# A change to a kernel

A Trainium2 kernel in Tile. Each change is traced through the code before it is run; then its result is given, and at the end why.

## The inputs

From the reference program:

~~~python
D_MODEL = 1024
BATCH = 1
SEQ = 1024
DEPTH = 1
N_META = 16
HEAD_DIM = 64
ATTN_HEADS = (D_MODEL // 2) // HEAD_DIM
KV_HEADS = 2
GQA_GROUP = ATTN_HEADS // KV_HEADS
ATTN_WIDTH = ATTN_HEADS * HEAD_DIM
KV_WIDTH = KV_HEADS * HEAD_DIM
LRU_WIDTH = D_MODEL // 2
LRU_BLOCKS = 8
LRU_BLOCK = LRU_WIDTH // LRU_BLOCKS
LRU_C = 8.0
CONV_WIDTH = 4
WINDOW = 128
BLOCK = 128
PAD = BLOCK - N_META
MIX_WIDTH = ATTN_WIDTH + LRU_WIDTH
IN_WIDTH = ATTN_WIDTH + 2 * KV_WIDTH + 2 * LRU_WIDTH
D_FF = 4 * D_MODEL
EPS = 1e-6
NEG = -1e30
kernel_name = "hymba_griffin_swa_sink_hybrid"
_drawn_inputs = setup_inputs
def setup_inputs(seed: int = 0) -> dict:
    key = jax.random.key(seed)
    ks = jax.random.split(key, 20)
    f32 = jnp.float32
    def nrm(k, shape, scale):
        return jax.random.normal(k, shape, f32) * scale
    u = jax.random.uniform(ks[10], (DEPTH, LRU_WIDTH), f32, 0.9, 0.999)
    a0 = u ** (1.0 / LRU_C)
    lru_lambda = jnp.log(a0) - jnp.log1p(-a0)
    return {
        "x": nrm(ks[0], (BATCH, SEQ, D_MODEL), 1.0),
        "meta_tokens": nrm(ks[1], (N_META, D_MODEL), 1.0),
        "g_pre_mix": 1.0 + nrm(ks[2], (DEPTH, D_MODEL), 0.05),
        "w_in": nrm(ks[3], (DEPTH, D_MODEL, IN_WIDTH), D_MODEL ** -0.5),
        "conv_w": nrm(ks[4], (DEPTH, CONV_WIDTH, LRU_WIDTH), CONV_WIDTH ** -0.5),
        "conv_b": nrm(ks[5], (DEPTH, LRU_WIDTH), 0.01),
        "w_a": nrm(ks[6], (DEPTH, LRU_BLOCKS, LRU_BLOCK, LRU_BLOCK), LRU_BLOCK ** -0.5),
        "b_a": nrm(ks[7], (DEPTH, LRU_WIDTH), 0.01),
        "w_x": nrm(ks[8], (DEPTH, LRU_BLOCKS, LRU_BLOCK, LRU_BLOCK), LRU_BLOCK ** -0.5),
        "b_x": nrm(ks[9], (DEPTH, LRU_WIDTH), 0.01),
        "lru_lambda": lru_lambda,
        "attn_sinks": nrm(ks[11], (DEPTH, ATTN_HEADS), 0.5),
        "w_out": nrm(ks[12], (DEPTH, MIX_WIDTH, D_MODEL), MIX_WIDTH ** -0.5),
        "g_post_mix": 1.0 + nrm(ks[13], (DEPTH, D_MODEL), 0.05),
        "g_pre_ffn": 1.0 + nrm(ks[14], (DEPTH, D_MODEL), 0.05),
        "w_ff1": nrm(ks[15], (DEPTH, D_MODEL, D_FF), D_MODEL ** -0.5),
        "w_ff2": nrm(ks[16], (DEPTH, D_FF, D_MODEL), D_FF ** -0.5),
        "g_post_ffn": 1.0 + nrm(ks[17], (DEPTH, D_MODEL), 0.05),
    }
def setup_inputs(seed=0):
    import zlib
    import numpy as np
    out = dict(_drawn_inputs(seed))
    spreads = {}
    factors = {'b_a': 33.567, 'b_x': 25.66, 'attn_sinks': 8.0}
    for name, (base, spread) in spreads.items():
        noise = np.random.default_rng([zlib.crc32(name.encode()), seed]).standard_normal(out[name].shape)
        drawn = base * np.exp(spread * noise) if base else spread * noise
        out[name] = __import__('jax').numpy.asarray(drawn.astype(out[name].dtype))
    for name, factor in factors.items():
        out[name] = (out[name] * factor).astype(out[name].dtype)
    return out
~~~

## The kernel

This version passes the check below.

~~~python
import math
from contextlib import ExitStack, contextmanager
import concourse.bass as bass
import concourse.tile as tile
from concourse import mybir
from concourse.masks import make_identity
from concourse._compat import with_exitstack
F32 = mybir.dt.float32
F32R = mybir.dt.float32r
AF = mybir.ActivationFunctionType
ALU = mybir.AluOpType
PSUM = bass.MemoryType.PSUM
DRAM = bass.MemoryType.DRAM
P = 128
D = 1024
KC = D // P
T = 1024
NMETA = 16
TT = T + NMETA
HD = 64
NPAIR = 4
NLRU = 4
DFF = 4096
NFF = DFF // P
EPS = 1e-6
NEG = -1e30
FILL_LAG = 1000
Q_COL, K_COL, V_COL, X_COL, Y_COL = 0, 512, 640, 768, 1280
@with_exitstack
def hybrid_layer(
    ctx: ExitStack,
    tc: tile.TileContext,
    x, meta_tokens, g_pre_mix, w_in, conv_w, conv_b, w_a, b_a, w_x, b_x,
    lru_lambda, attn_sinks, w_out, g_post_mix, g_pre_ffn, w_ff1, w_ff2,
    g_post_ffn, out,
):
    nc = tc.nc
    x, out = x[0], out[0]
    w_in, w_out, w_ff1, w_ff2 = w_in[0], w_out[0], w_ff1[0], w_ff2[0]
    const = ctx.enter_context(tc.tile_pool(name="const", bufs=1))
    small = ctx.enter_context(tc.tile_pool(name="small", bufs=4))
    slab = ctx.enter_context(tc.tile_pool(name="slab", bufs=1))
    ps = ctx.enter_context(tc.tile_pool(name="ps", bufs=2, space=PSUM))
    dpool = ctx.enter_context(tc.tile_pool(name="dpool", bufs=1, space=DRAM))
    bufs = {"raw": 2, "ws": 4, "a": 16, "b": 17, "c": 8, "d": 4, "e": 2}
    uid = [0]
    def slot(tag, shape, dt=F32):
        uid[0] += 1
        return slab.tile(shape, dt, tag=tag, name=f"{tag}{uid[0]}", bufs=bufs[tag])
    def pair(tag, shape):
        return slot(tag, shape, F32R), slot(tag, shape, F32R)
    def bank(tag, shape=(P, 512)):
        uid[0] += 1
        return ps.tile(list(shape), F32, tag=tag, name=f"ps_{tag}{uid[0]}")
    def f32(ap):
        return ap.bitcast(F32)
    @contextmanager
    def deferred(n):
        tc.cur_priority += n
        yield
        tc.cur_priority -= n
    last_lut = [None]
    def lut(*args, **kwargs):
        ins = nc.scalar.activation(*args, **kwargs).ins
        if last_lut[0] is not None:
            tc.add_manual_dep(
                ins, last_lut[0],
                mybir.DependencyInfo(
                    mybir.DependencyClass.NoSync, mybir.DependencyReason.DATA
                ),
                reason="lut",
            )
        last_lut[0] = ins.name
        return ins
    def split(hi, lo, src, eng=None):
        if eng is None:
            nc.scalar.copy(hi, src)
        else:
            eng.tensor_copy(hi, src)
        low = nc.vector.tensor_tensor(lo, src, f32(hi), op=ALU.subtract).ins
        mark[0] = low.name
        return low
    mark = [None]
    def behind(name, *inss):
        for ins in inss:
            tc.add_manual_dep(
                ins, name,
                mybir.DependencyInfo(
                    mybir.DependencyClass.NoSync, mybir.DependencyReason.DATA
                ),
                reason="order",
            )
    def split_scaled(hi, lo, src, scale):
        high = nc.scalar.activation(hi, src, AF.Copy, scale=scale).ins
        low = nc.vector.scalar_tensor_tensor(
            lo, src, scale, f32(hi), op0=ALU.mult, op1=ALU.subtract
        ).ins
        return high, low
    def mm3(dst, lhs, rhs, start, stop):
        (lh, ll), (rh, rl) = lhs, rhs
        nc.tensor.matmul(dst, lh, rh, start=start, stop=False, skip_group_check=True)
        nc.tensor.matmul(dst, lh, rl, start=False, stop=False, skip_group_check=True)
        last_mm[0] = nc.tensor.matmul(
            dst, ll, rh, start=False, stop=stop, skip_group_check=True
        ).ins.name
    last_mm = [None]
    ident = const.tile([P, P], F32, name="ident")
    make_identity(nc, ident)
    meta_t = slot("d", [NMETA, D])
    nc.sync.dma_start(meta_t, meta_tokens)
    xt = []
    def load_x(i):
        t_ = slot("c", [P, D])
        nc.sync.dma_start(t_, x[i * P : (i + 1) * P, :])
        xt.append(t_)
    load_x(0)
    load_x(1)
    g_r = slot("e", [16, P])
    nc.sync.dma_start(g_r[0:8, :], g_pre_mix.rearrange("o (k p) -> (o k) p", p=P))
    nc.sync.dma_start(g_r[8:16, :], g_pre_ffn.rearrange("o (k p) -> (o k) p", p=P))
    gcol = const.tile([P, 16], F32, name="gcol")
    pg = bank("o")
    nc.tensor.transpose(pg[:, :16], g_r, ident[:16, :16])
    nc.vector.tensor_copy(gcol, pg[:, :16])
    g_mix_col, g_ffn_col = gcol[:, 0:8], gcol[:, 8:16]
    half_pow = const.tile([P, 1], F32, name="half_pow")
    nc.gpsimd.memset(half_pow, -0.5)
    def rstd_of(ssq_parts, n=P):
        ms = small.tile([P, 1], F32, name="ms", tag="ms")
        if len(ssq_parts) == 1:
            nc.gpsimd.tensor_scalar(ms[:n], ssq_parts[0], EPS, None, op0=ALU.add)
        else:
            nc.vector.scalar_tensor_tensor(
                ms[:n], ssq_parts[0], EPS, ssq_parts[1], op0=ALU.add, op1=ALU.add
            )
        rs = small.tile([P, 1], F32, name="rs", tag="rs")
        last_pow[0] = nc.gpsimd.tensor_tensor(
            rs[:n], ms[:n], half_pow[:n], op=ALU.pow
        ).ins.name
        return rs[:n]
    last_pow = [None]
    eps_col = const.tile([P, 1], F32, name="eps_col")
    def load_root(ins):
        nc.gpsimd.memset(eps_col, EPS)
        root = small.tile([P, 1], F32, name="root", tag="root")
        behind(ins.name, lut(root, eps_col, AF.Sqrt))
    def root_rstd(ssq, bias, n=P):
        sd = small.tile([P, 1], F32, name="sd", tag="sd")
        lut(sd[:n], ssq, AF.Sqrt, bias=bias)
        rs = small.tile([P, 1], F32, name="rs", tag="rs")
        nc.vector.reciprocal(rs[:n], sd[:n])
        return rs[:n]
    def load_cols(cols, tag="ws"):
        raw = slot("raw", [P, KC, P])
        o = 0
        for c0, n in cols:
            w, lo = c0
            nc.sync.dma_start(
                raw[:, :, o : o + n],
                w[:, lo : lo + n].rearrange("(k p) c -> p k c", p=P),
            )
            o += n
        hi, lo_ = pair(tag, [P, KC, P])
        split(hi, lo_, raw)
        return hi, lo_
    def w_q(j):
        return load_cols(
            [((w_in, Q_COL + HD * j), HD), ((w_in, Q_COL + HD * (j + 4)), HD)]
        )
    def w_x_chunk(c):
        return load_cols([((w_in, X_COL + P * c), P)])
    def w_y_chunk(c):
        return load_cols([((w_in, Y_COL + P * c), P)])
    u = [pair("a", [P, TT]) for _ in range(KC)]
    RMS_SC = 1.0 / math.sqrt(D)
    def norm_rows(src, n, link=False):
        xn = slot("d", [P, D])
        ssq = small.tile([P, 1], F32, name="ssq", tag="ssq")
        ins = nc.scalar.activation(
            xn[:n], src, AF.Square, scale=RMS_SC, accum_out=ssq[:n]
        ).ins
        if link:
            chained(0, ins)
        rs = rstd_of([ssq[:n]], n)
        ins = nc.vector.tensor_scalar(xn[:n], src, rs, None, op0=ALU.mult).ins
        if link:
            chained(1, ins)
        return xn
    def project(w, pieces, sink):
        wh, wl = w
        for t0, n in pieces:
            acc = bank("acc")
            for kc in range(KC):
                uh, ul = u[kc]
                mm3(
                    acc[:, :n], (wh[:, kc, :], wl[:, kc, :]),
                    (uh[:, t0 : t0 + n], ul[:, t0 : t0 + n]),
                    kc == 0, kc == KC - 1,
                )
            sink(acc[:, :n], t0, n)
    def part(acc, w, piece, k, last=2):
        t0, n = piece
        for kc in range(KC):
            last_mm[0] = nc.tensor.matmul(
                acc[:, :n], w[k // 2][:, kc, :], u[kc][k % 2][:, t0 : t0 + n],
                start=k == 0 and kc == 0, stop=k == last and kc == KC - 1,
                skip_group_check=True,
            ).ins.name
    ALL = [(0, 272), (272, 256), (528, 256), (784, 256)]
    REAL2 = [(16, 512), (528, 512)]
    kx = pair("b", [P, T])
    HALF = (slice(0, HD), slice(HD, P))
    zero = slot("ws", [P, 256])
    nc.vector.memset(zero, 0.0)
    km = const.tile([P, 2, P], F32R, name="km")
    vm = const.tile([P, 2, P], F32R, name="vm")
    nc.vector.tensor_copy(km.rearrange("p a b -> p (a b)"), zero)
    flip = [0]
    def normed(b):
        rows = [(meta_t, NMETA)] if b == 0 else []
        rows += [(xt[2 * b], P), (xt[2 * b + 1], P)]
        return [(norm_rows(s[:m], m), m) for s, m in rows]
    last = [None, None]
    def chained(e, ins):
        if last[e] is not None:
            behind(last[e], ins)
        last[e] = ins.name
    def high_w(raw, tag="ws"):
        hi, lo = pair(tag, [P, KC, P])
        chained(0, nc.scalar.copy(hi, raw).ins)
        return hi, lo
    def low_w(w, raw):
        chained(1, nc.vector.tensor_tensor(w[1], raw, f32(w[0]), op=ALU.subtract).ins)
    def transposed(b, xn, after=None):
        t0, n = ALL[b]
        for kc in range(KC):
            flip[0] += 1
            pt = bank(("pt", "o", "s")[flip[0] % 3])
            o = 0
            for s, m in xn:
                ins = nc.tensor.transpose(
                    pt[:, o : o + m], s[:m, kc * P : (kc + 1) * P], ident[:m, :m]
                )
                if after:
                    behind(after, ins.ins)
                o += m
            uh, ul = u[kc]
            high = split_scaled(
                uh[:, t0 : t0 + n], ul[:, t0 : t0 + n], pt[:, :n],
                g_mix_col[:, kc : kc + 1],
            )
            if b == 0:
                chained(0, high[0])
                chained(1, high[1])
    def fetch(cols, tag="raw"):
        raw = slot(tag, [P, KC, P])
        o = 0
        for lo, n in cols:
            nc.sync.dma_start(
                raw[:, :, o : o + n],
                w_in[:, lo : lo + n].rearrange("(k p) c -> p k c", p=P),
            )
            o += n
        return raw
    def split_w(raw, tag="ws"):
        hi, lo_ = pair(tag, [P, KC, P])
        split(hi, lo_, raw)
        return hi, lo_
    xn = normed(0)
    rk = fetch([(K_COL, P)])
    rv = fetch([(V_COL, P)])
    rq = fetch([(Q_COL, HD), (Q_COL + 4 * HD, HD)], "e")
    load_x(2)
    load_x(3)
    rx = fetch([(X_COL, P)], "e")
    for i in range(4, 8):
        load_x(i)
    wk = high_w(rk, "b")
    transposed(0, xn)
    low_w(wk, rk)
    wv = high_w(rv, "b")
    low_w(wv, rv)
    wq = high_w(rq)
    low_w(wq, rq)
    nsink = const.tile([P, 8], F32, name="nsink")
    nc.sync.dma_start(nsink, attn_sinks[0].partition_broadcast(P))
    prm_r = slot("d", [8, 512])
    nc.sync.dma_start(prm_r[0:4, :], conv_w[0])
    for i, src in ((4, conv_b), (7, lru_lambda)):
        nc.sync.dma_start(prm_r[i : i + 1, :], src)
    for i, src in enumerate((b_a, b_x)):
        for s in range(2):
            nc.sync.dma_start(
                prm_r[5 + s : 6 + s, :].rearrange("o (c t k) -> t o c k", t=2, k=HD)[i],
                src.rearrange("o (c t k) -> t o c k", t=2, k=HD)[s],
            )
    vk = [slot("b", [P, 8, P], F32R) for _ in range(2)]
    vt = slot("c", [P, TT])
    def sink_k(acc, t0, n):
        o = NMETA if t0 == 0 else 0
        c = slice(t0 + o - NMETA, t0 - NMETA + n)
        parts = [(kx[0][:, c], kx[1][:, c], acc[:, o:])]
        if o:
            mk = slice(P - NMETA, P)
            parts.append((km[:, 0, mk], km[:, 1, mk], acc[:, :NMETA]))
        for e in range(2):
            for hi, lo, src in parts:
                if e == 0:
                    ins = nc.scalar.copy(hi, src).ins
                else:
                    ins = nc.vector.tensor_tensor(lo, src, f32(hi), op=ALU.subtract).ins
                if o:
                    chained(e, ins)
    def sink_v(acc, t0, n):
        ins = nc.scalar.copy(vt[:, t0 : t0 + n], acc).ins
        if t0 == 0:
            chained(0, ins)
    def new_q():
        q = pair("b", [P, T])
        def sink_q(acc, t0, n):
            c = slice(t0 - NMETA, t0 - NMETA + n)
            split_scaled(q[0][:, c], q[1][:, c], acc, -(HD ** -0.5))
        return q, sink_q
    def new_x(tag="d"):
        xr = slot(tag, [P, TT])
        def sink_x(acc, t0, n):
            nc.scalar.copy(xr[:, t0 : t0 + n], acc)
        return xr, sink_x
    done = [None, None]
    q0, sink_q0 = new_q()
    xr0, sink_x0 = new_x("c")
    for b in range(4):
        if b:
            transposed(b, xn if b == 1 else normed(b), done[b])
        piece = ALL[b]
        if b == 0:
            acc = [bank("acc"), bank("acc")]
            for a, w in zip(acc, (wk, wv)):
                part(a, w, piece, 0)
                part(a, w, piece, 1)
            xn = [(norm_rows(xt[2], P, True), P)]
            part(acc[0], wk, piece, 2)
            sink_k(acc[0][:, : piece[1]], *piece)
            xn.append((norm_rows(xt[3], P, True), P))
            part(acc[1], wv, piece, 2)
            sink_v(acc[1][:, : piece[1]], *piece)
            wx = high_w(rx)
            low_w(wx, rx)
            for w, (t0, n), sink in ((wq, (16, 256), sink_q0), (wx, piece, sink_x0)):
                acc = bank("acc")
                for k in range(3):
                    part(acc, w, (t0, n), k)
                sink(acc[:, :n], t0, n)
            done.append(last_mm[0])
            continue
        project(wk, [piece], sink_k)
        project(wv, [piece], sink_v)
        project(wq, [piece], sink_q0)
        project(wx, [piece], sink_x0)
        done.append(last_mm[0])
    prm = const.tile([P, NLRU, 8], F32, name="prm")
    pp = bank("o")
    for c in range(NLRU):
        nc.tensor.transpose(
            pp[:, c * 8 : (c + 1) * 8], prm_r[:, c * P : (c + 1) * P], ident[:8, :8]
        )
    nc.vector.tensor_copy(prm.rearrange("p a b -> p (a b)"), pp[:, :32])
    nc.vector.tensor_scalar(nsink, nsink, -1.0, None, op0=ALU.mult)
    above = const.tile([P, P], F32, name="above")
    nc.gpsimd.memset(above, 1.0)
    nc.gpsimd.affine_select(
        out=above, in_=above, pattern=[[1, P]], compare_op=ALU.is_gt, fill=0.0, base=0,
        channel_multiplier=-1,
    )
    above_i = above.bitcast(mybir.dt.int32)
    far = const.tile([P, P - NMETA], F32, name="far")
    nc.gpsimd.memset(far, -NEG)
    lam = prm[:, :, 7]
    sm = [const.tile([P, NLRU], F32, name=f"sm{i}") for i in range(5)]
    base_e = const.tile([P, NLRU], F32, name="base_e")
    nc.vector.memset(base_e, math.e)
    nabs, ee, sv, s2, acc4 = sm
    nc.vector.scalar_tensor_tensor(nabs, lam, -1.0, lam, op0=ALU.mult, op1=ALU.min)
    nc.gpsimd.tensor_tensor(ee, base_e, nabs, op=ALU.pow)
    nc.vector.tensor_scalar(sv, ee, 2.0, None, op0=ALU.add)
    nc.vector.reciprocal(sv, sv)
    nc.vector.tensor_tensor(sv, sv, ee, op=ALU.mult)
    nc.vector.tensor_tensor(s2, sv, sv, op=ALU.mult)
    nc.vector.tensor_scalar(acc4, s2, 1.0 / 15, 1.0 / 13, op0=ALU.mult, op1=ALU.add)
    for k in (11, 9, 7, 5, 3, 1):
        nc.vector.tensor_tensor(acc4, acc4, s2, op=ALU.mult)
        nc.vector.tensor_scalar(acc4, acc4, 1.0 / k, None, op0=ALU.add)
    nc.vector.tensor_tensor(acc4, acc4, sv, op=ALU.mult)
    nc.vector.tensor_scalar(sv, lam, -1.0, 0.0, op0=ALU.mult, op1=ALU.max)
    nc.vector.scalar_tensor_tensor(sv, acc4, 2.0, sv, op0=ALU.mult, op1=ALU.add)
    m8sp = const.tile([P, NLRU], F32, name="m8sp")
    m4sp = const.tile([P, NLRU], F32, name="m4sp")
    nc.vector.tensor_scalar(m8sp, sv, -8.0, None, op0=ALU.mult)
    nc.vector.tensor_scalar(m4sp, sv, -4.0, None, op0=ALU.mult)
    def put_v(dst, src):
        for h in range(2):
            hi, lo = dst[h][..., HALF[h]], dst[h][..., HALF[1 - h]]
            split(hi, lo, src[..., HALF[h]])
    vmt = const.tile([P, P], F32, name="vmt")
    nc.gpsimd.memset(vmt, 0.0)
    nc.gpsimd.tensor_copy(vmt[:, P - NMETA :], vt[:, :NMETA])
    pv = bank("o")
    nc.tensor.transpose(pv[:, :P], vmt, ident)
    put_v([vm[:, 0, :], vm[:, 1, :]], pv[:, :P])
    for b in range(2):
        pv = bank("pt", (P, 4, P))
        for i in range(4):
            o = NMETA + (4 * b + i) * P
            nc.tensor.transpose(pv[:, i, :], vt[:, o : o + P], ident)
        put_v([vk[0][:, 4 * b : 4 * b + 4, :], vk[1][:, 4 * b : 4 * b + 4, :]], pv)
    at = [[None] * 4 for _ in range(2)]
    def at_pair(cp):
        for half in range(2):
            at[half][cp] = pair("b", [P, 2, 512])
    def scores(j, half, q):
        sn = slot("c", [P, 2, 4, P + 1])
        negm = small.tile([P, 2, 4], F32, name="negm", tag="negm")
        den = small.tile([P, 2, 4], F32, name="den", tag="den")
        rden = small.tile([P, 2, 4], F32, name="rden", tag="rden")
        for h in range(2):
            nc.gpsimd.tensor_copy(
                sn[:, h, :, P], nsink[:, j + 4 * h : j + 4 * h + 1].to_broadcast([P, 4])
            )
        for bp in range(2):
            sp_ = [bank("s", (P, 2, 256)) for _ in range(2)]
            for i in range(2):
                b = 4 * half + 2 * bp + i
                cq = slice(b * P, (b + 1) * P)
                if b == 0:
                    cols = [(slice(0, P), km, None), (slice(P, 256), kx, slice(0, P))]
                else:
                    cols = [(slice(0, 256), kx, slice((b - 1) * P, (b + 1) * P))]
                for dst, k_, c in cols:
                    for n, (x0, x1) in enumerate(((0, 0), (0, 1), (1, 0))):
                        for h in range(2):
                            r = HALF[h]
                            key = km[r, x1, :] if k_ is km else kx[x1][r, c]
                            nc.tensor.matmul(
                                sp_[h][:, i, dst], q[x0][r, cq], key, start=n == 0,
                                stop=n == 2, skip_group_check=True,
                            )
            for h in range(2):
                s_ = sn[:, h, 2 * bp : 2 * bp + 2, 0:P]
                nc.scalar.copy(s_, sp_[h][:, :, P:256])
                nc.vector.copy_predicated(
                    s_, above_i.rearrange("p (a b) -> p a b", a=1).to_broadcast([P, 2, P]),
                    sp_[h][:, :, 0:P],
                )
                if half == 0 and bp == 0:
                    w = slice(0, P - NMETA)
                    nc.vector.copy_predicated(sn[:, h, 0, w], above_i[:, w], far)
        for h in range(2):
            nc.vector.tensor_reduce(
                negm[:, h, :], sn[:, h], axis=mybir.AxisListType.X, op=ALU.min
            )
            for k in range(4):
                lut(
                    sn[:, h, k, :], sn[:, h, k, :], AF.Exp, scale=-1.0,
                    bias=negm[:, h, k : k + 1], accum_out=den[:, h, k : k + 1],
                )
            nc.vector.reciprocal(rden[:, h, :], den[:, h, :])
            nc.vector.tensor_tensor(
                sn[:, h, :, 0:P], sn[:, h, :, 0:P],
                rden[:, h, :].to_broadcast([P, 4, P]), op=ALU.mult,
            )
        return sn
    def attend(j, half, sn):
        flat = sn.rearrange("p a b c -> p (a b c)")
        pp = []
        for h in range(2):
            ph, pl = (slot("c", [P, 4, 2, P], F32R) for _ in range(2))
            pt = bank("pt")
            for i in range(4):
                nc.tensor.transpose(pt[:, i * P : (i + 1) * P], sn[:, h, i, 0:P], ident)
            pt = pt.rearrange("p (a b) -> p a b", a=4)
            split(ph[:, :, 0], pl[:, :, 0], pt)
            for p_ in (ph, pl):
                for s, g, op in ((1, 1, ALU.is_ge), (0, -1, ALU.is_gt)):
                    nc.gpsimd.affine_select(
                        out=p_[:, :, s], in_=f32(p_[:, :, 0]), pattern=[[0, 4], [g, P]],
                        compare_op=op, fill=0.0, base=0, channel_multiplier=-g,
                    )
            pp.append([t_.rearrange("p a b c -> p (a b c)") for t_ in (ph, pl)])
        for h in range(2):
            po = bank("o")
            def av(kb, oc, n, pc, first, last):
                v = vm[:, h, :] if kb == 0 else vk[h][:, kb - 1, :]
                for k, p_ in enumerate(pp[h]):
                    nc.tensor.matmul(
                        po[:, oc : oc + n], v, p_[:, pc : pc + n],
                        start=first and k == 0, stop=last and k == 1,
                        skip_group_check=True,
                    )
            kb0 = 4 * half
            av(kb0, 0, P, 0, True, False)
            for i in range(3):
                av(kb0 + 1 + i, i * P, 256, P + 256 * i, False, False)
            av(kb0 + 4, 3 * P, P, 7 * P, False, True)
            r, o = HALF[h], HALF[1 - h]
            whole = flat[r, 0:512]
            nc.scalar.copy(whole, po[o, :])
            nc.vector.tensor_tensor(whole, po[r, :], whole, op=ALU.add)
        ah, al = at[half][j // 2]
        split(ah[:, j % 2, :], al[:, j % 2, :], flat[:, 0:512])
    xc = [None] * NLRU
    def conv(c, xr, tag="d"):
        y = slot(tag, [P, TT])
        nc.vector.tensor_scalar(
            y, xr, prm[:, c, 3:4], prm[:, c, 4:5], op0=ALU.mult, op1=ALU.add
        )
        for k in (2, 1, 0):
            s = 3 - k
            nc.vector.scalar_tensor_tensor(
                y[:, s:], xr[:, : TT - s], prm[:, c, k : k + 1], y[:, s:],
                op0=ALU.mult, op1=ALU.add,
            )
        xc[c] = y
    ys = [None] * NLRU
    def fill_q(j):
        def run(w):
            q, sink = new_q()
            project(w, REAL2, sink)
            qs[j] = q
        return run
    def fill_x(c):
        def run(w):
            xr, sink = new_x()
            project(w, ALL, sink)
            conv(c, xr, "b" if c == 3 else "d")
        return run
    def fill_y(c):
        def run(w):
            y = slot("b" if c == 1 else "d", [P, T])
            def sink(acc, t0, n):
                nc.vector.tensor_copy(y[:, t0 - NMETA : t0 - NMETA + n], acc)
            project(w, REAL2, sink)
            ys[c] = y
        return run
    qs = [q0] + [None] * 3
    conv(0, xr0)
    fills = []
    for kind, j in (("q", 1), ("x", 1), ("q", 2), ("x", 2), ("q", 3), ("x", 3)):
        if kind == "q":
            fills.append((lambda j=j: w_q(j), fill_q(j)))
        else:
            fills.append((lambda j=j: w_x_chunk(j), fill_x(j)))
    for c in range(NLRU):
        fills.append((lambda c=c: w_y_chunk(c), fill_y(c)))
    loaded = [fills[0][0]()]
    def next_fill():
        i = len(loaded) - 1
        if i + 1 < len(fills):
            loaded.append(fills[i + 1][0]())
        else:
            loaded.append(None)
        fills[i][1](loaded[i])
    prev = None
    for j in range(NPAIR):
        for half in range(2):
            if j % 2 == 0 and half == 0:
                at_pair(j // 2)
            gate_after = last_lut[0]
            sn = scores(j, half, qs[j])
            if True:
                with deferred(FILL_LAG):
                    next_fill()
            if prev is not None:
                attend(*prev)
            prev = (j, half, sn)
    attend(*prev)
    graw = slot("e", [P, NLRU, P])
    for i, w in enumerate((w_a, w_x)):
        for s in range(2):
            nc.sync.dma_start(
                graw[HALF[s], :, HD * i : HD * i + HD],
                w[0, s::2].rearrange("n c d -> c n d"),
            )
    gw = slot("e", [P, 2, NLRU, P], F32R)
    behind(gate_after, nc.scalar.copy(gw[:, 0], graw).ins)
    nc.vector.tensor_tensor(gw[:, 1], graw, f32(gw[:, 0]), op=ALU.subtract)
    rg = [None] * NLRU
    def gates(c):
        ch, cl = pair("b", [P, TT])
        split(ch, cl, xc[c])
        z = [slot("c", [P, TT]) for _ in range(2)]
        for t0, n in ((0, 348), (348, 348), (696, 344)):
            acc = []
            for s in range(2):
                flip[0] += 1
                acc.append(bank(("s", "pt", "o")[flip[0] % 3]))
            for k, (a, b) in enumerate(((0, ch), (0, cl), (1, ch))):
                for s in range(2):
                    nc.tensor.matmul(
                        acc[s][:, :n], gw[HALF[s], a, c, :], b[HALF[s], t0 : t0 + n],
                        start=k == 0, stop=k == 2, skip_group_check=True,
                    )
            for s in range(2):
                lut(
                    z[s][:, t0 : t0 + n], acc[s][:, :n], AF.Sigmoid,
                    bias=prm[:, c, 5 + s : 6 + s],
                )
        gi = f32(ch)
        for s in range(2):
            nc.gpsimd.dma_start(gi[HALF[s]], z[s][HALF[1]])
        nc.gpsimd.dma_start(z[0][HALF[1]], z[1][HALF[0]])
        rg[c] = *z, gi
    def scaled_x(c):
        nc.vector.tensor_tensor(rg[c][1], rg[c][2], xc[c], op=ALU.mult)
    av = [None] * NLRU
    def decay(c):
        r = rg[c][0]
        av[c] = slot("b", [P, TT])
        lut(av[c], r, AF.Exp, scale=m8sp[:, c : c + 1])
        lut(r, r, AF.Tanh, scale=m4sp[:, c : c + 1])
    def recur(c):
        r, gi, _ = rg[c]
        lut(r, r, AF.Sqrt, scale=-1.0)
        nc.vector.scalar_tensor_tensor(r, av[c], 1.0, r, op0=ALU.add, op1=ALU.mult)
        nc.vector.tensor_tensor(gi, gi, r, op=ALU.mult)
        nc.vector.tensor_tensor_scan(r, av[c], gi, 0.0, op0=ALU.mult, op1=ALU.add)
    def rec_out(c, half, eng=None):
        o = 512 * half
        y, h = ys[c][:, o : o + 512], rg[c][0]
        nc.vector.tensor_tensor(y, y, h[:, NMETA + o : NMETA + o + 512], op=ALU.mult)
        ah, al = at[half][2 + c // 2]
        split(ah[:, c % 2, :], al[:, c % 2, :], y, eng)
    wo_raw = [None] * KC
    def load_wo(kc, tag):
        raw = slot(tag, [P, D])
        if kc < 4:
            nc.sync.dma_start(raw[0:HD, :], w_out[HD * kc : HD * kc + HD, :])
            o = HD * (kc + 4)
            nc.sync.dma_start(raw[HD:P, :], w_out[o : o + HD, :])
        else:
            nc.sync.dma_start(raw, w_out[P * kc : P * kc + P, :])
        wo_raw[kc] = raw
    wo = [None] * KC
    def split_wo(kc, tag, eng=None):
        wo[kc] = pair(tag, [P, D])
        split(wo[kc][0], wo[kc][1], wo_raw[kc], eng)
    for c in range(NLRU):
        gates(c)
        if c:
            scaled_x(c - 1)
    scaled_x(NLRU - 1)
    for _ in range(2):
        next_fill()
    for cs in ((0, 1), (2, 3)):
        for c in cs:
            decay(c)
        for c in cs:
            recur(c)
        if cs[0] == 0:
            load_wo(0, "raw")
            load_wo(1, "raw")
            load_wo(2, "d")
            load_wo(3, "raw")
            split_wo(0, "ws", nc.vector)
            for kc in range(1, 4):
                split_wo(kc, "a")
        at[0][2 + cs[0] // 2] = pair("b", [P, 2, 512])
        for c in cs:
            for half in range(2):
                y = ys[c][:, 512 * half : 512 * half + 512]
                lut(y, y, AF.Gelu_apprx_tanh)
        for c in cs:
            rec_out(c, 0, nc.vector if c == 1 else None)
        for kc in range(4 + cs[0], 6 + cs[0]):
            load_wo(kc, ("d", "raw")[kc % 2])
            split_wo(kc, "a")
    for cp in (2, 3):
        at[1][cp] = pair("b", [P, 2, 512])
    for c in range(NLRU):
        rec_out(c, 1)
    gmix_b = slot("e", [P, D])
    nc.scalar.dma_start(gmix_b, g_post_mix[0].partition_broadcast(P))
    t4_dram = dpool.tile([P, 2, 4, 512], F32, name="t4_dram")
    u2f = [[None] * 4 for _ in range(2)]
    def out_mm(t, po, kcs):
        half, o = t // 4, (t % 4) * P
        s = slice(o, o + P)
        for n in range(2):
            c = slice(512 * n, 512 * n + 512)
            for kc in kcs:
                ah, al = at[half][kc // 2]
                mm3(
                    po[n], (ah[:, kc % 2, s], al[:, kc % 2, s]),
                    (wo[kc][0][:, c], wo[kc][1][:, c]), kc == 0, kc == KC - 1,
                )
    def out_banks(t):
        tag = ("pt", "o", "acc", "s", "pt", "acc", "s", "pt")[t]
        return [bank(tag), bank(tag)]
    def out_norm(t, po):
        xr = slot("d", [P, D])
        nc.sync.dma_start(xr, x[t * P : (t + 1) * P, :])
        h = slot("raw", [P, D])
        ssq = [small.tile([P, 1], F32, name=f"sq{n}", tag=f"sq{n}") for n in range(2)]
        for n in range(2):
            c = slice(512 * n, 512 * n + 512)
            nc.scalar.activation(
                h[:, c], po[n], AF.Square, scale=RMS_SC, accum_out=ssq[n]
            )
        rs = rstd_of(ssq)
        for n in range(2):
            c = slice(512 * n, 512 * n + 512)
            nc.vector.scalar_tensor_tensor(
                h[:, c], po[n], rs, gmix_b[:, c], op0=ALU.mult, op1=ALU.mult
            )
        nc.vector.tensor_tensor(h, h, xr, op=ALU.add)
        nc.sync.dma_start(out[t * P : (t + 1) * P, :], h)
        ssq2 = small.tile([P, 1], F32, name="ssq", tag="ssq")
        nc.scalar.activation(xr, h, AF.Square, scale=RMS_SC, accum_out=ssq2)
        rs2 = rstd_of([ssq2])
        nc.vector.tensor_scalar(xr, h, rs2, None, op0=ALU.mult)
        return xr
    def u2_tiles(t, xn):
        half = t // 4
        if u2f[half][0] is None:
            u2f[half] = [slot("c", [P, 2, 512]) for _ in range(4)]
        o = (t % 4) * P
        for k4 in range(0, KC, 4):
            pt = bank("o", (P, 4, P))
            for i in range(4):
                kc = k4 + i
                nc.tensor.transpose(pt[:, i, :], xn[:, kc * P : (kc + 1) * P], ident)
            for i in range(0, 4, 2):
                kc = k4 + i
                dst = u2f[half][kc // 2]
                if k4:
                    nc.vector.tensor_tensor(
                        dst[:, :, o : o + P], pt[:, i : i + 2, :],
                        g_ffn_col[:, kc : kc + 2].to_broadcast([P, 2, P]), op=ALU.mult,
                    )
                    continue
                for n in range(2):
                    nc.scalar.activation(
                        dst[:, n, o : o + P], pt[:, i + n, :], AF.Copy,
                        scale=g_ffn_col[:, kc + n : kc + n + 1],
                    )
    w1v = w_ff1.rearrange("(b k p) c -> b p k c", b=2, p=P)
    def w1_load(dst, b, p, a0, a1):
        c0 = 256 * p
        nc.sync.dma_start(dst, w1v[b][:, :, c0 + P * a0 : c0 + P * a1])
    def combine(dst, x0, x1, op):
        return nc.vector.tensor_tensor(dst, x0, x1, op=op).ins
    def operand(tiles):
        pairs = []
        for t_ in tiles:
            hi, lo = pair("b", [P, 2, 512])
            split(hi, lo, t_)
            pairs.append((hi, lo))
        return pairs
    def product(acc, w, op, first):
        wh, wl = w
        for kc in range(4):
            hh, ll = op[kc // 2]
            mm3(
                acc, (wh[:, kc, :], wl[:, kc, :]), (hh[:, kc % 2, :], ll[:, kc % 2, :]),
                first and kc == 0, kc == 3,
            )
    LO, HI = slice(0, P), slice(P, 2 * P)
    s_dram = dpool.tile([16, P, 4, 256], F32, name="s_dram")
    def prep_a(p, late=None):
        r0 = slot("raw", [P, 4, 256])
        w1_load(r0, 0, p, 0, 2)
        r1 = slot("a" if 2 <= p < 6 else "d", [P, 4, 256])
        w1_load(r1, 1, p, 0, 2)
        a11, a21, a12, a22 = r0[:, :, LO], r0[:, :, HI], r1[:, :, LO], r1[:, :, HI]
        sums = [
            combine(a22, a21, a22, ALU.add), combine(a21, a11, a21, ALU.subtract)
        ]
        if late:
            behind(late, *sums)
        hi, lo = pair("ws", [P, 4, 256])
        if p in a11_early:
            split(hi[:, :, HI], lo[:, :, HI], a21)
            first = a11_early[p]
        else:
            split(hi, lo, r0)
            first = hi[:, :, LO], lo[:, :, LO]
        combine(a11, a22, a11, ALU.subtract)
        hl = slot("e", [P, 2, 4, P], F32R)
        split(hl[:, 0], hl[:, 1], a11)
        combine(a12, a12, a11, ALU.subtract)
        nc.gpsimd.dma_start(s_dram[p], r1)
        return first, (hl[:, 0], hl[:, 1]), (hi[:, :, HI], lo[:, :, HI])
    def early(b, p0, hl):
        raw = slot("raw", [P, 2, 4, P])
        for k in range(2):
            w1_load(raw[:, k], b, p0 + k, 0, 1)
        split(*hl, raw)
        return {p0 + k: (hl[0][:, k], hl[1][:, k]) for k in range(2)}
    a11_early, a12_early = {}, {}
    def fetch_b(p):
        r1 = slot(("e", "raw")[p % 2], [P, 4, 256])
        nc.sync.dma_start(r1, s_dram[p])
        return r1
    def prep_b(p):
        hi, lo = pair("ws", [P, 4, 256])
        split(hi, lo, raw_b.pop(p))
        return (hi[:, :, HI], lo[:, :, HI]), (hi[:, :, LO], lo[:, :, LO])
    def fetch_c(p):
        r1 = slot(("e", "raw")[third.index(p) % 2], [P, 4, 256])
        w1_load(r1, 1, p, 0, 2)
        return r1
    def prep_c(p):
        r1 = raw_c.pop(p)
        hi, lo = pair("ws", [P, 4, 256])
        split(hi, lo, r1)
        return (hi[:, :, LO], lo[:, :, LO]), (hi[:, :, HI], lo[:, :, HI])
    fb = {k: [None] * 8 for k in ("11", "12", "21", "22")}
    FTAG = {
        "11": ["d", "b", "d", "b", "c", "b", "b", "b"],
        "12": ["a"] * 8, "21": ["a"] * 8, "22": ["c"] * 7 + ["d"],
    }
    def block(k, p):
        q = p // 2
        if fb[k][q] is None:
            fb[k][q] = slot(FTAG[k][q], [P, 2, 512])
        return fb[k][q][:, p % 2, :]
    def activate(k, q):
        t_ = fb[k][q]
        nc.scalar.activation(t_, t_, AF.Relu)
        return nc.scalar.activation(t_, t_, AF.Square).ins
    pos = [out_banks(t) for t in range(4)]
    for t in range(4):
        out_mm(t, pos[t], range(4))
    for t in range(4):
        out_mm(t, pos[t], range(4, 6))
    xns = {}
    wa, ya = {}, {}
    ESH = [P, 2, 4, P]
    def p1(p, w):
        ya[p] = bank(("acc", "s")[p // 2 % 2])
        product(ya[p], w, b11, True)
        nc.scalar.copy(block("11", p), ya[p])
    def p2(p, w):
        y2 = bank("pt")
        product(y2, w, b21, True)
        nc.vector.tensor_tensor(block("11", p), y2, block("11", p), op=ALU.add)
    for t in range(8):
        po = pos[t] if t < 4 else out_banks(t)
        out_mm(t, po, range(6 if t < 4 else 0, KC))
        for t_ in {4: (0,), 5: (2,), 6: (4,), 7: (5,)}.get(t, ()):
            u2_tiles(t_, xns[t_])
        xns[t] = out_norm(t, po)
        for t_ in {4: (1,), 5: (3,), 7: (6,)}.get(t, ()):
            u2_tiles(t_, xns[t_])
        if t == 4:
            a11_early.update(early(0, 0, pair("a", ESH)))
        if t == 5:
            b11 = operand(u2f[0][0:2])
            a12_early.update(early(1, 0, pair("ws", ESH)))
        if t == 6:
            b21 = operand(u2f[0][2:4])
            hl = slot("b", ESH, F32R), slot("e", ESH, F32R)
            a11_early.update(early(0, 2, hl))
    for p in range(2):
        p1(p, a11_early[p])
    for p in range(2):
        p2(p, a12_early[p])
    t3 = [slot("a", [P, 2, 512]) for _ in range(2)]
    t2 = [slot("a", [P, 2, 512]) for _ in range(2)]
    ot2 = [pair("b", [P, 2, 512]) for _ in range(2)]
    def t_sums(c):
        for i in range(2):
            combine(t3[i][:, :, c], u2f[1][2 + i][:, :, c], u2f[1][i][:, :, c], ALU.subtract)
            combine(t2[i][:, :, c], t3[i][:, :, c], u2f[0][i][:, :, c], ALU.add)
            hi, lo = ot2[i]
            split(hi[:, :, c], lo[:, :, c], t2[i][:, :, c])
    t_sums(slice(0, 3 * P))
    wa[0] = prep_a(0)
    u2_tiles(7, xns[7])
    t_sums(slice(3 * P, 4 * P))
    urgent = mark[0]
    for p in range(2, 4):
        p1(p, a11_early[p])
    a12_early.update(early(1, 2, pair("a", ESH)))
    for p in range(2, 4):
        p2(p, a12_early[p])
    ot3 = [pair("b", [P, 2, 512]) for _ in range(2)]
    for i in range(2):
        behind(urgent, split(*ot3[i], t3[i]))
    wa[1] = prep_a(1, urgent)
    def t_rest(k):
        i = k % 2
        if k < 2:
            behind(mark[0], combine(u2f[1][i], u2f[1][i], u2f[0][i], ALU.subtract))
        elif k < 4:
            behind(mark[0], combine(t2[i], u2f[0][2 + i], t2[i], ALU.subtract))
        else:
            hl = pair("a", [P, 2, 512])
            late = mark[0]
            behind(late, split(*hl, t2[i]))
            for n in range(2):
                nc.sync.dma_start(t4_dram[:, n, 2 * i : 2 * i + 2, :], f32(hl[n]))
    raw_b, raw_c = {}, {}
    for p in range(16):
        if p + 2 < 16:
            wa[p + 2] = prep_a(p + 2, None if p else urgent)
        if p >= 13:
            raw_b[p - 13] = fetch_b(p - 13)
        product(ya[p], wa[p][1], ot2, False)
        nc.scalar.copy(block("12", p), ya[p])
        if 4 <= p + 2 < 16:
            p1(p + 2, wa[p + 2][0])
        product(ya[p], wa[p][2], ot3, False)
        nc.scalar.copy(block("21", p), ya[p])
        if 3 <= p < 9:
            t_rest(p - 3)
        if p == 14:
            ot1 = operand(u2f[1][0:2])
    third = [4, 5, 0, 6, 1, 7, 2, 8, 3] + list(range(9, 16))
    wb = {0: prep_b(0)}
    ob22 = operand(u2f[1][2:4])
    yb = {}
    def p5(p):
        yb[p] = bank(("pt", "o")[p % 2])
        product(yb[p], wb[p][0], ot1, True)
        nc.vector.tensor_tensor(block("22", p), yb[p], block("21", p), op=ALU.add)
    p5(0)
    for p in range(16):
        if p + 3 < 16:
            raw_b[p + 3] = fetch_b(p + 3)
        elif p > 13:
            raw_c[third[p - 14]] = fetch_c(third[p - 14])
        if p + 1 < 16:
            wb[p + 1] = prep_b(p + 1)
            p5(p + 1)
        if p == 15:
            wc = {third[0]: prep_c(third[0])}
        product(yb[p], wb[p][1], ob22, False)
        nc.vector.tensor_tensor(block("12", p), yb[p], block("12", p), op=ALU.add)
        if p % 2:
            activate("22", p // 2)
            squared = activate("12", p // 2)
        if p == 2:
            ob21 = operand(u2f[0][2:4])
    ot4 = [pair("b", [P, 2, 512]) for _ in range(2)]
    for n in range(2):
        for i in range(2):
            nc.sync.dma_start(f32(ot4[i][n]), t4_dram[:, n, 2 * i : 2 * i + 2, :])
    def product_by_parts(acc, w, op):
        for k, (a, b) in enumerate(((0, 0), (1, 0), (0, 1))):
            for kc in range(4):
                nc.tensor.matmul(
                    acc, w[a][:, kc, :], op[kc // 2][b][:, kc % 2, :],
                    start=k == 0 and kc == 0, stop=k == 2 and kc == 3,
                    skip_group_check=True,
                )
    w2v = w_ff2.rearrange("(q s a p) (b c) -> q a b p s c", s=2, a=2, p=P, b=2)
    ADD, SUB = ALU.add, ALU.subtract
    PLAN = [
        (("12", "22", ADD), ((0, 0),), (("1", 0, 1.0), ("1", 1, -1.0))),
        (("12", "11", SUB), ((0, 0), (0, 1), ADD), (("1", 1, 1.0),)),
        (("11", "22", ADD), ((0, 0), (1, 1), ADD), (("0", 0, 1.0), ("1", 1, 1.0))),
        (("11",), ((0, 1), (1, 1), SUB), (("0", 1, 1.0), ("1", 1, 1.0))),
        (("22",), ((1, 0), (0, 0), SUB), (("0", 0, 1.0), ("1", 0, 1.0))),
        (("11", "21", ADD), ((1, 1),), (("0", 0, -1.0), ("0", 1, 1.0))),
        (("21", "22", SUB), ((1, 0), (1, 1), ADD), (("0", 0, 1.0),)),
    ]
    LASTW = [
        ("b", None), ("e", "raw"), ("b", None), ("b", None), ("raw", "e"), ("b", None),
        ("e", "raw"), ("b", None),
    ]
    def fetch_2(n):
        i, q = steps[n]
        wx = PLAN[i][1]
        tags = (("raw", "e"), ("e", "raw"))[n % 2] if i < 6 else LASTW[q]
        raws = []
        for (a, b), tag in zip(wx[:2], tags):
            if len(wx) == 3 and wx[2] is ADD and raws and (
                q % 3 < 2 if i < 6 else tag is None
            ):
                nc.gpsimd.dma_start(raws[0], w2v[q, a, b], accum_op=ADD)
                break
            r = slot(tag, [P, 2, 512])
            nc.sync.dma_start(r, w2v[q, a, b])
            raws.append(r)
        return raws
    def prep_2(n, tag="ws"):
        i, q = steps[n]
        fx, wx, _ = PLAN[i]
        raws = raw_2.pop(n)
        if len(raws) == 2:
            ins = combine(raws[0], raws[0], raws[1], wx[2])
            if i == 6:
                behind(w_low[0], ins)
        wh, wl = pair(tag, [P, 2, 512])
        w_low[0] = split(wh, wl, raws[0]).name
        if len(fx) == 3:
            f = slot("b", [P, 2, 512])
            combine(f, fb[fx[0]][q], fb[fx[1]][q], fx[2])
        else:
            f = fb[fx[0]][q]
        fh, fl = pair("b", [P, 2, 512])
        split(fh, fl, f)
        return fh, fl, wh, wl
    facc = {}
    steps = [(i, q) for i in range(7) for q in range(8)]
    ready, raw_2 = {}, {}
    w_low = [None]
    load_root(squared)
    done = set()
    for n, p in enumerate(third):
        if n + 2 < 16:
            raw_c[third[n + 2]] = fetch_c(third[n + 2])
        if n >= 13:
            raw_2[n - 13] = fetch_2(n - 13)
        if n + 1 < 16:
            wc[third[n + 1]] = prep_c(third[n + 1])
        if n == 15:
            ready[0] = prep_2(0)
        if p not in a12_early:
            y2 = bank(("acc", "s")[p % 2])
            product(y2, wc[p][0], ob21, True)
            nc.vector.tensor_tensor(block("11", p), y2, block("11", p), op=ALU.add)
        y4 = bank(("pt", "o")[p % 2])
        if n == 0:
            product_by_parts(y4, wc[p][1], ot4)
        else:
            product(y4, wc[p][1], ot4, True)
        nc.vector.tensor_tensor(block("21", p), y4, block("21", p), op=ALU.add)
        done.add(p)
        if p ^ 1 in done:
            activate("11", p // 2)
            activate("21", p // 2)
    COLS = (slice(0, 512), slice(512, 1024))
    def squares(sq, src, n):
        p_ = small.tile([P, 1], F32, name=f"sq{n}", tag=f"sq{n}")
        nc.scalar.activation(sq, src, AF.Square, scale=RMS_SC, accum_out=p_)
        return p_
    def finish_early(j):
        acc = facc["1", j]
        o = slot("a", [P, D])
        ssq = [squares(o[:, c], acc[:, c], n) for n, c in enumerate(COLS)]
        nc.scalar.activation(ssq[0], ssq[0], AF.Identity, bias=eps_col)
        rs = root_rstd(ssq[1], ssq[0])
        nc.vector.scalar_tensor_tensor(
            o, acc, rs, gffn_b, op0=ALU.mult, op1=ALU.mult
        )
        t = 4 + j
        nc.gpsimd.dma_start(out[t * P : (t + 1) * P, :], o, accum_op=ALU.add)
    halves = {}
    def finish_half(j):
        o = slot("a", [P, D])
        acc, c = facc["0", j], COLS[1]
        ssq = small.tile([P, 1], F32, name=f"late{j}", tag=f"late{j}", bufs=1)
        nc.scalar.activation(
            o[:, c], acc[:, c], AF.Square, scale=RMS_SC, accum_out=ssq
        )
        nc.scalar.activation(ssq, ssq, AF.Identity, bias=eps_col)
        h = None
        if j > 2:
            h = slot("d", [P, D])
            nc.sync.dma_start(h, out[j * P : (j + 1) * P, :])
            behind(w_low[0], combine(o[:, c], acc[:, c], gffn_b[:, c], ALU.mult))
        halves[j] = h, o, ssq
    def finish_late(j, y, parts):
        h, o, ssq = halves[j]
        acc = facc["0", j]
        for k, c in enumerate(parts):
            yield k
            ins = combine(acc[:, c], y[k], acc[:, c], ALU.add)
            if k == 1:
                behind(w_low[0], ins)
            if j < 3:
                w_low[0] = nc.vector.scalar_tensor_tensor(
                    o, acc, root_rstd(squares(o[:, c], acc[:, c], 0), ssq), gffn_b,
                    op0=ALU.mult, op1=ALU.mult,
                ).ins.name
                nc.gpsimd.dma_start(out[j * P : (j + 1) * P, :], o, accum_op=ALU.add)
                continue
            part = small.tile([P, 1], F32, name=f"part{k}", tag=f"part{k}")
            nc.vector.tensor_tensor_reduce(
                out=o[:, c], in0=acc[:, c], in1=acc[:, c], scale=RMS_SC * RMS_SC,
                scalar=ssq, op0=ALU.mult, op1=ALU.add, accum_out=part,
            )
            ssq = part
            if k == 1:
                rs = root_rstd(ssq, 0.0)
            w_low[0] = combine(o[:, c], acc[:, c], gffn_b[:, c], ALU.mult).name
        if j < 3:
            return
        for c, eng in zip(COLS[::-1], (nc.sync, nc.scalar)):
            w_low[0] = nc.vector.scalar_tensor_tensor(
                o[:, c], o[:, c], rs, h[:, c], op0=ALU.mult, op1=ALU.add
            ).ins.name
            eng.dma_start(out[j * P : (j + 1) * P, c], o[:, c])
    written = set()
    def evict(i, j, y, late):
        for half, b, sign in PLAN[i][2]:
            if (half, j) not in facc:
                facc[half, j] = slot("b" if half == "1" else "a", [P, D])
            dst = facc[half, j][:, COLS[b]]
            if (half, j, b) not in written:
                written.add((half, j, b))
                nc.scalar.activation(dst, y, AF.Copy, scale=sign)
            elif sign > 0:
                behind(late, combine(dst, y, dst, ALU.add))
            else:
                behind(late, combine(dst, dst, y, ALU.subtract))
    def step_mm(acc, j, q, ops, cols):
        fh, fl, wh, wl = ops
        c = slice(j * P, (j + 1) * P)
        for s_ in range(2):
            mm3(
                acc, (fh[:, s_, c], fl[:, s_, c]),
                (wh[:, s_, cols], wl[:, s_, cols]),
                q == 0 and s_ == 0, q == 7 and s_ == 1,
            )
    HALVES = (slice(0, 256), slice(256, 512))
    def col_parts(i, j):
        return HALVES if i == 6 and j == 3 else COLS[:1]
    LAST = 3
    EARLY = [(5, 3), (5, 5), (5, 7), (6, 1)]
    old = None
    fetched = 3
    for n, (i, q) in enumerate(steps):
        while fetched < min(n + (4 if n < 45 else 6), len(steps)):
            raw_2[fetched] = fetch_2(fetched)
            fetched += 1
        if n + 1 < len(steps):
            late = w_low[0]
            ready[n + 1] = prep_2(n + 1, "a" if n + 1 >= len(steps) - LAST else "ws")
        if q == 0:
            old = None if i == 0 else accs
            accs = [[bank(("acc", "s", "pt", "o")[j])] for j in range(4)]
            if i == 6:
                evict(5, 0, old[0][0], late)
                accs[3] = [accs[3][0][:, :256], bank("acc")[:, :256]]
        if n < len(steps) - LAST:
            for j in range(4):
                for acc, cols in zip(accs[j], col_parts(i, j)):
                    step_mm(acc, j, q, ready[n], cols)
            del ready[n]
        if old and (q > 0 or i < 6) and q < 4:
            evict(i - 1, q, old[q][0], late)
        if i == 5 and q == 0:
            gffn_b = slot("a", [P, D])
            nc.scalar.dma_start(gffn_b, g_post_ffn[0].partition_broadcast(P))
        if (i, q) in EARLY:
            finish_early(EARLY.index((i, q)))
        if i == 6 and 1 <= q < 5:
            finish_half(q - 1)
    for j in range(4):
        parts = col_parts(6, j)
        for k in finish_late(j, accs[j], parts):
            for n in sorted(ready):
                step_mm(accs[j][k], j, steps[n][1], ready[n], parts[k])
_INS = ['x', 'meta_tokens', 'g_pre_mix', 'w_in', 'conv_w', 'conv_b', 'w_a', 'b_a', 'w_x',
        'b_x', 'lru_lambda', 'attn_sinks', 'w_out', 'g_post_mix', 'g_pre_ffn', 'w_ff1',
        'w_ff2', 'g_post_ffn']
_OUTS = [((1, 1024, 1024), 'float32')]
def kernel(**inputs):
    import numpy as _np
    import concourse.bacc as _bacc
    import concourse.tile as _tile
    from concourse import mybir as _mybir
    from concourse.bass_utils import run_bass_kernel_spmd as _run
    nc = _bacc.Bacc(
        "TRN2", target_bir_lowering=False, num_devices=1, dynamic_dma_scratch_size=1024
    )
    arrays, args = {}, []
    for name in _INS:
        a = _np.ascontiguousarray(inputs[name])
        arrays[f"in_{name}_dram"] = a
        args.append(nc.dram_tensor(f"in_{name}_dram", a.shape, _mybir.dt.from_np(a.dtype), kind="ExternalInput").ap())
    for i, (shape, dtype) in enumerate(_OUTS):
        dt = _mybir.dt.from_np(_np.dtype(dtype))
        args.append(nc.dram_tensor(f"out_{i}_dram", shape, dt, kind="ExternalOutput").ap())
    with _tile.TileContext(nc, schedule_with_timeline_sim=True) as tc:
        hybrid_layer(tc, *args)
    r = _run(nc, [arrays], core_ids=[0])
    got = tuple(r.results[0][f"out_{i}_dram"] for i in range(len(_OUTS)))
    return got[0]
~~~

## The check

Each version is built for the chip and then run in the instruction-level simulator with its race detector on. The run must end, and the outputs must be finite and agree with the reference within bounds. A version can fail by a data race, a semaphore race, a deadlock, NaN or inf, wrong values, a read of memory that it has not written, or a refusal by the build. The simulator fills memory that was never written with NaN and refuses most reads of bytes that still belong to an earlier tile. Tile gives a tile its slot at its first write; tiles of one tag take their slots in the order in which the code first writes them, while other ready work may be reordered; a deadlock over slots is found when the kernel is built.

## Change 1, to the kernel above

~~~diff
--- before.py
+++ after.py
@@ -520,7 +520,7 @@
                 op0=ALU.mult, op1=ALU.add,
             )
         xc[c] = y
-    ys = [None] * NLRU
+    ys, y_copies = [None] * NLRU, {}
     def fill_q(j):
         def run(w):
             q, sink = new_q()
@@ -537,7 +537,8 @@
         def run(w):
             y = slot("b" if c == 1 else "d", [P, T])
             def sink(acc, t0, n):
-                nc.vector.tensor_copy(y[:, t0 - NMETA : t0 - NMETA + n], acc)
+                ins = nc.vector.tensor_copy(y[:, t0 - NMETA : t0 - NMETA + n], acc).ins
+                y_copies.setdefault(c, ins.name)
             project(w, REAL2, sink)
             ys[c] = y
         return run
@@ -610,7 +611,7 @@
         nc.gpsimd.dma_start(z[0][HALF[1]], z[1][HALF[0]])
         rg[c] = *z, gi
     def scaled_x(c):
-        nc.vector.tensor_tensor(rg[c][1], rg[c][2], xc[c], op=ALU.mult)
+        return nc.vector.tensor_tensor(rg[c][1], rg[c][2], xc[c], op=ALU.mult).ins
     av = [None] * NLRU
     def decay(c):
         r = rg[c][0]
@@ -645,11 +646,10 @@
         split(wo[kc][0], wo[kc][1], wo_raw[kc], eng)
     for c in range(NLRU):
         gates(c)
-        if c:
-            scaled_x(c - 1)
-    scaled_x(NLRU - 1)
-    for _ in range(2):
+    for c in range(2, NLRU):
         next_fill()
+        for k in (0, 1) if c == 2 else (2, 3):
+            behind(y_copies[c], scaled_x(k))
     for cs in ((0, 1), (2, 3)):
         for c in cs:
             decay(c)
~~~

### Trace

1. The diff, hunk by hunk.
   - `ys, y_copies = [None] * NLRU, {}` adds a Python dictionary and touches no memory.
   - The sink in `fill_y` keeps the instruction of its copy out of the PSUM "acc" bank. `y_copies.setdefault(c, ins.name)` keeps the name of the first copy for each `c`.
   - `scaled_x` now returns its instruction. Operands are unchanged: it writes `rg[c][1]` (tag "c") and reads `rg[c][2]` (tag "b") and `xc[c]` (tag "d", or "b" for c = 3).
   - The gate loop loses its `scaled_x` calls. A new loop over c = 2, 3 calls `next_fill()` and then places two `scaled_x` calls behind `y_copies[c]`: 0 and 1 behind `y_copies[2]`, 2 and 3 behind `y_copies[3]`.

2. Do the dictionary keys exist when they are read? `fills` holds, by index, q1, x1, q2, x2, q3, x3, y0, y1, y2, y3. `loaded` starts with one entry, and `next_fill` takes `i = len(loaded) - 1`. The loop over `NPAIR` and two halves calls it 8 times, so indices 0 to 7 run and y1 is the last of them. The first call in the new loop has i = 8 and runs y2. The second has i = 9 and runs y3; there `i + 1 < len(fills)` is false and `None` is appended. Inside `fill_y(c)` the sink closes over that function's own `c`, so y2 stores under key 2 and y3 under key 3. Both lookups succeed. `REAL2` has two pieces, (16, 512) and (528, 512), and `setdefault` keeps the copy of the first one, which is also the first write of the tile `y`.

3. Which way does the new edge point? `behind(name, *inss)` calls `tc.add_manual_dep(ins, name, ...)`, with the later instruction first and an already issued name second. `lut` uses the same call to place each activation after `last_lut[0]`. So `scaled_x(0)` and `scaled_x(1)` may be scheduled only after the first y2 copy. Both ends are VectorE instructions, and the NoSync edge fixes their order in that engine's stream.

4. What does the first y2 copy itself need? It is the first write of `y = slot("b" if c == 1 else "d", [P, T])` with c = 2, so it must obtain a "d" slot. `bufs` gives "d" four slots. The tag has to be counted at this point.
   - `meta_t`, the `norm_rows` tiles and `prm_r` are "d" tiles whose last readers are the early transposes and normalisation. They are gone.
   - `conv(0, xr0)` uses the default tag "d", so `xc[0]` takes one slot. `xr0` itself came from `new_x("c")`.
   - x1: `new_x()` takes a "d" for `xr`, and `conv` takes a "d" for `xc[1]`. The `xr` tile dies after the conv.
   - x2: likewise, `xc[2]` stays.
   - x3: `xr` is a "d" and dies. `conv(c, xr, "b" if c == 3 else "d")` puts `xc[3]` in "b".
   - y0 takes a "d" and y1 takes a "b".
   Left live after the pair loop are `xc[0]`, `xc[1]`, `xc[2]` and `ys[0]`: 4 of 4. `gates` allocates no "d" tiles (its `slab` tiles are "b" and "c"), so nothing changes before y2. The y2 tile is the fifth and must wait until one of those four is released.

5. Which of the four can be released before the y2 copy? A tile is released after all its accessors.
   - `xc[0]`: read by `split(ch, cl, xc[c])` in `gates(0)` and by `scaled_x(0)`. The second is behind `y_copies[2]`.
   - `xc[1]`: read by `gates(1)` and by `scaled_x(1)`, which is also behind `y_copies[2]`.
   - `xc[2]`: read by `gates(2)` and by `scaled_x(2)`, which is behind `y_copies[3]`. That copy first writes the y3 tile, also tag "d". First writes of one tag follow code order, so y3 gets its slot after y2.
   - `ys[0]`: read and rewritten by the Gelu loop `lut(y, y, AF.Gelu_apprx_tanh)` and by `rec_out(0, 0)` and `rec_out(0, 1)`. The recurrence result that `rec_out(0, ...)` uses is `rg[0][0]`, from `recur(0)`, whose `gi * r` chain is followed by the scan into `r`.

6. Does `ys[0]` offer an exit, since `recur(0)` reads `rg[0][0]` and `rg[0][1]`? In `recur`, `r, gi, _ = rg[c]` binds `gi` to `rg[c][1]`, the tile `scaled_x(c)` writes. The line `nc.vector.tensor_tensor(gi, gi, r, op=ALU.mult)` therefore reads what `scaled_x(0)` produced, and the scan reads it in turn. So the last use of `ys[0]` also comes after `scaled_x(0)`, hence after the y2 copy. All four holders depend on the copy that waits for one of them.

7. Compare with the order before the change. There `scaled_x(0)` came after `gates(1)` with no edge to any y copy, so `xc[0]` was released with nothing more to wait for, and y2 took its slot; `xc[1]` served y3. Moving the calls later in the text would by itself only change priority, because other ready work may be reordered past the waiting copy. The `behind` edge is what removes that freedom: `scaled_x(0)` is never ready while the y2 copy lacks its slot. The loop is closed:
   y2 copy → "d" slot → release of `xc[0]` → `scaled_x(0)` → y2 copy.
   Priority cannot break it, since each link is a hard condition.

8. The remaining places, briefly.
   - Tag "c": four gates take 2 z tiles each, 8 of 8. `z[1]` already lived until `recur`, so the delayed `scaled_x` lengthens nothing there.
   - Tag "b": `at` holds four pairs (8 slots), `xc[3]` and `ys[1]` make 10, and the four `ch` tiles kept as `gi` bring 14. One transient `cl` gives 15 of 17. `xc[3]` and the `ch` tiles live longer now, but the next "b" takers are the `decay` tiles, after this point in code order.
   - Tag "ws": each y weight is one pair, so two pairs fill 4 slots, as for earlier fills.
   - Operands of `scaled_x` are unchanged fp32 SBUF views on VectorE, so no engine rule is newly engaged. `rg[c]` is set by `gates(c)` before any read.
   - Values and races: the data edges through `rg` and `xc` are still tracked from tile accesses. No unordered access appears.

9. Weighing. The only fault found is the cycle of steps 4 to 7, and it holds on every schedule because all four "d" slots are accounted for and each release leads back to the same copy. It is met while the slots are being assigned, during the build, before any simulated instruction could give a wrong value. The forecast is a deadlock over the slots of tag "d".

Verdict before the run: it deadlocks (chance of passing: 3 in 100).

### Result

The version deadlocked.

~~~text
DeadlockException: Deadlock detected!
Tile d332_2661 (needed by I-2687, InstTensorCopy from kernel.py::540) is waiting for a slot of tag 'd' of pool 'slab' (bufs=4); all of that tag's slots are held by d111_905, d144_1215, d186_1622, d249_2161.
Tile ps_acc336_2717 (needed by I-2718, InstMatmult from kernel.py::101) is waiting for a slot of tag 'acc' of pool 'ps' (bufs=2); all of that tag's slots are held by ps_acc333_2662, ps_acc334_2688.
Tile a346_2801 (needed by I-2803, InstTensorCopy from kernel.py::77) is waiting for a slot of tag 'a' of pool 'slab' (bufs=16); all of that tag's slots are held by a10_94, a11_95, a12_96, a13_97, a14_98, a15_99, a16_100, a17_101, a18_102, a19_103, a20_104, a21_105, a6_90, a7_91, a8_92, a9_93.
Tile ps_pt391_3183 (needed by I-3185, InstMatmult from kernel.py::101) is waiting for a slot of tag 'pt' of pool 'ps' (bufs=2); all of that tag's slots are held by ps_pt375_2895, ps_pt376_2896.
Tile ps_s421_3417 (needed by I-3419, InstMatmult from kernel.py::101) is waiting for a slot of tag 's' of pool 'ps' (bufs=2); all of that tag's slots are held by ps_s381_2901, ps_s382_2902.
Tile raw357_2831 (needed by I-2832, InstDMACopy from kernel.py::641) is waiting for a slot of tag 'raw' of pool 'slab' (bufs=2); all of that tag's slots are held by raw341_2788, raw343_2794.
If the tiles on a line above must be live at the same time, raise bufs= for their tag or give some of them another tag.
  line 1177, in kernel: with _tile.TileContext(nc, schedule_with_timeline_sim=True) as tc:
~~~

## Trying a fix

Steps 4 to 7 found this: d332_2661, waiting at line 540, is y2's tile, and the four named holders fill tag "d" (bufs=4). The "behind" call closes the cycle. Giving y2 a "b" slot opens it and keeps the delay; y3 then takes a "d" slot that scaled_x(0) releases.

~~~diff
--- before.py
+++ after.py
@@ -536,5 +536,5 @@
     def fill_y(c):
         def run(w):
-            y = slot("b" if c == 1 else "d", [P, T])
+            y = slot("b" if c in (1, 2) else "d", [P, T])
             def sink(acc, t0, n):
                 ins = nc.vector.tensor_copy(y[:, t0 - NMETA : t0 - NMETA + n], acc).ins
~~~

With y2 in "b", its copy waits for no "d" release, so scaled_x(0) and scaled_x(1) run and free "d" for y3. Tag "b" stands at 15 with a transient cl; y2 makes 16. Two decay tiles reach 17 once cl is gone and xc[3] is released. Before the last at pair the count is 16; ys[1] gives the missing slot. The remaining risk is an overlooked "b" holder. Chance of passing: 90 in 100.

The patched version passed the check.

The run confirms that moving y2 to tag "b" cures the fault for the check; the patched version was not run on a chip. All four `scaled_x` edges stay, and the patch takes a "b" slot, so that the second tile of the last `at` pair needs a slot released before it, which the release of `ys[1]` can give. One count in the forecast is false: "Two decay tiles reach 17 once cl is gone and xc[3] is released" describes at most 15, since the `scaled_x(3)` that releases `xc[3]` is also the last use of its `ch` tile; 17 holds while `xc[3]` and all four `ch` tiles are still live.

## Why change 1 failed

The deciding rule is Tile's: a slot frees only after every accessor of its tile, so an ordering edge on a tile's last reader also delays its slot. In the kernel before the change `scaled_x` carries no edge to a y copy, so `xc[0]` could be released first.

On a chip. The build stops while the instructions are being ordered, so no program exists and nothing reaches a chip.

The trace in hindsight. The forecast of a deadlock was right, and by the real cause; steps 4 to 6 decided it. The recount of `next_fill` agrees: eight calls cover indices 0 to 7, ending with y1, and y2 and y3 are indices 8 and 9. The result settles step 9's claim that the stop falls in the build and step 4's that y2 is a blocked tile. The patched version's pass agrees with step 8's count for tag "b", which leaves room for y2, and shows no second fault behind the first.

To carry over. When a manual ordering edge puts any accessor of a tile behind an instruction that first writes a new tile, count the slots of the new tile's tag and follow what releases each holder; if every release leads back to that first write, the build deadlocks.
